# A change to a kernel

A Trainium2 kernel in Tile. Each change is traced through the code before it is run; then its result is given, and at the end why.

## The inputs

From the reference program:

~~~python
D_MODEL = 1024
BATCH = 1
SEQ = 1024
DEPTH = 1
CHUNK = 64
N_LEFT_CHUNKS = 8
BAND = (N_LEFT_CHUNKS + 1) * CHUNK
ATT_HEADS = 8
ATT_HEAD_DIM = 64
D_ATT = ATT_HEADS * ATT_HEAD_DIM
D_CONV = D_MODEL // 2
CONV_WIDTH = 3
MAX_REL = 128
N_REL = 2 * MAX_REL + 1
EPS = 1e-6
NEG_BIG = -1e30
IN_SIZES = (D_ATT, D_ATT, D_ATT, D_ATT, D_CONV, D_CONV, D_CONV, D_CONV, D_MODEL, D_MODEL)
IN_COLS = sum(IN_SIZES)
IN_SPLITS = tuple(int(s) for s in np.cumsum(IN_SIZES)[:-1])
N_MEM = 256
HEAD_DIM = 64
A_HEADS = 8
A_WIDTH = A_HEADS * HEAD_DIM
IDX_HEADS = 4
IDX_DIM = 64
TOPK_MAX = 256
B_HEADS = 4
B_VDIM = 2 * HEAD_DIM
B_WIDTH = B_HEADS * B_VDIM
MIX_WIDTH = A_WIDTH + B_WIDTH
IN_SIZES_2 = (A_WIDTH, HEAD_DIM, HEAD_DIM, IDX_HEADS * IDX_DIM, IDX_DIM, IDX_HEADS,
            2 * B_HEADS * HEAD_DIM, 2 * B_HEADS * HEAD_DIM, B_WIDTH)
IN_COLS_2 = sum(IN_SIZES_2)
X_HEADS = 4
X_HEAD_DIM = D_MODEL // X_HEADS
D_FF = 2816
CONV_W = 3
ROPE_THETA = 10000.0
Q_BLOCK = 128
def setup_inputs(seed=0):
    out = dict(first_inputs(seed))
    for name, value in second_inputs(seed + 1).items():
        if name != "x":
            out[name + "_2"] = value
    return out
def setup_inputs(seed=0):
    import zlib
    import numpy as np
    out = dict(_drawn_inputs(seed))
    spreads = {}
    factors = {'rel_bias': 6.65,
     'conv_b': 5.764,
     'g_mix_2': 2.784,
     'g_qa_2': 8.0,
     'g_ka_2': 8.0,
     'g_qb_2': 5.704,
     'g_kb_2': 5.765,
     'lam_k1_2': 8.0,
     'g_xattn_2': 8.0,
     'g_mem_2': 8.0,
     'g_xq_2': 8.0,
     'g_xk_2': 8.0,
     'g_ffn_2': 4.126,
     'conv_b_2': 5.611}
    for name, (base, spread) in spreads.items():
        noise = np.random.default_rng([zlib.crc32(name.encode()), seed]).standard_normal(out[name].shape)
        drawn = base * np.exp(spread * noise) if base else spread * noise
        out[name] = __import__('jax').numpy.asarray(drawn.astype(out[name].dtype))
    for name, factor in factors.items():
        out[name] = (out[name] * factor).astype(out[name].dtype)
    return out
~~~

## The kernel

This version passes the check below. Parts that the changes do not touch are left out, as marked.

~~~python
import math
from contextlib import ExitStack
from itertools import chain
import concourse.bass as bass
import concourse.tile as tile
from concourse import mybir
F32 = mybir.dt.float32
F32R = mybir.dt.float32r
I32 = mybir.dt.int32
BF16 = mybir.dt.bfloat16
U16 = mybir.dt.uint16
AF = mybir.ActivationFunctionType
OP = mybir.AluOpType
AX = mybir.AxisListType
PSUM = bass.MemoryType.PSUM
DRAM = bass.MemoryType.DRAM
EPS = 1e-6
NEG = -1e30
LOWEST = -1.0e38
BIG = 3.0e38
LAM_INIT = 0.8 - 0.6 * math.exp(-0.3 * 0)
GELU_C = math.sqrt(2.0 / math.pi)
GV = {}
# ... lines 24 to 28 left out
NGV = _o
BV = {}
# ... lines 31 to 34 left out
NBV = _o
def weave(main, fill, rate):
    m = f = 0.0
    alive = True
    for c in main:
        m += c
        while alive and f < rate * m:
            c2 = next(fill, None)
            if c2 is None:
                alive = False
            else:
                f += c2
    return fill
def later(tc, gen, n):
    while True:
        p = tc.cur_priority
        tc.cur_priority = p + n
        c = next(gen, None)
        tc.cur_priority -= n
        if c is None:
            return
        yield c
def iweave(main, fill, rate):
    m = f = 0.0
    alive = True
    for c in main:
        m += c
        yield c
        while alive and f < rate * m:
            c2 = next(fill, None)
            if c2 is None:
                alive = False
# ... lines 67 to 69 left out
def drain(*streams):
    for s in streams:
        for _ in s:
            pass
DEPTH = 2
LAG = 7
LAG2 = 7
GATE = 7
TURN = 2
SEL = range(3, 33)
class Kernel:
    BUFS = {"U": 32, "P": 6, "PT": 4, "wr": 1, "wh": 2, "wl": 2, "st": 24, "st2": 2, "S": 2, "T": 2, "A": 1, "D": 1}
    PS = ("S", "T", "A", "D")
    def __init__(self, ctx, tc, I, out, stop=None):
        self.tc, self.nc, self.I, self.out, self.stop = tc, tc.nc, I, out, stop
        self.n = 0
        self.sb = ctx.enter_context(tc.tile_pool(name="sb", bufs=1))
        self.ps = ctx.enter_context(tc.tile_pool(name="ps", bufs=1, space=PSUM))
        self.dr = ctx.enter_context(tc.tile_pool(name="dr", bufs=1, space=DRAM))
        self.ptags = ["P"]
        self.pn = 0
        self.clock = self.hist_next = 0.0
        self.hist = []
    def t(self, tag, shape, dt=F32, name=None):
        self.n += 1
        pool = self.ps if tag in self.PS else self.sb
        return pool.tile(shape, dt, tag=tag, name=f"{name or tag}{self.n}", bufs=self.BUFS[tag])
    def big(self, tag, dt=F32):
        return self.t(tag, [128, 1024], dt)
    def st(self, n=32, dt=F32):
        return self.t("st", [128, 32], dt)[:, :n]
    def const(self, shape, dt=F32, name=None):
        self.n += 1
        return self.sb.tile(shape, dt, tag=f"c{self.n}", name=f"{name}{self.n}", bufs=1)
    def act(self, out, in_, f=AF.Copy, **kw):
        return self.nc.scalar.activation(out, in_, f, **kw)
    def tt(self, out, a, b, op):
        return self.nc.vector.tensor_tensor(out, a, b, op=op)
    def stt(self, out, a, s, b, op0, op1):
        return self.nc.vector.scalar_tensor_tensor(out, a, s, b, op0=op0, op1=op1)
    def ts(self, out, a, s1, s2, op0, op1=None, **kw):
        if op1 is None:
            return self.nc.vector.tensor_scalar(out, a, s1, None, op0=op0, **kw)
        return self.nc.vector.tensor_scalar(out, a, s1, s2, op0=op0, op1=op1, **kw)
    def split(self, hi, lo, src, scale=None):
        if scale is None:
            self.act(hi, src)
            self.tt(lo, src, hi.bitcast(F32), OP.subtract)
        else:
            self.act(hi, src, scale=scale)
            self.stt(lo, src, scale, hi.bitcast(F32), OP.mult, OP.subtract)
    def after(self, ins, gate):
        if gate is not None:
            self.tc.add_manual_dep(ins.ins, gate.ins.name,
                                   mybir.DependencyInfo(mybir.DependencyClass.Sync, mybir.DependencyReason.DATA),
                                   reason="load no earlier than its place")
    def load(self, x, ap, gate=None):
        self.after(self.nc.sync.dma_start(x, ap), gate)
        return x
    def ago(self, ns):
        for t, ins in reversed(self.hist):
            if t <= self.clock - ns:
                return ins
        return self.hist[0][1]
    def droom(self):
        self.n += 1
        return self.dr.tile([128, 1024], F32, name=f"sp{self.n}", tag=f"sp{self.n}", bufs=1)
    def dspill(self, src):
        dt = self.droom()
        self.nc.gpsimd.dma_start(dt, src)
        return dt
    pre = {}
    def presplit(self, key, tag):
        ap = self.I[key[0]][key[1:]]
        x, hi = self.load(self.big(tag), ap, self.ago(6000)), self.big(tag, F32R)
        lo = x.bitcast(F32R)
        self.split(hi, lo, x)
        self.halves[key] = [self.dspill(v.bitcast(F32)) for v in (hi, lo)]
    def parts(self, key, tags=("wh", "wl"), gate=None):
        r = [self.t(t, [128, 1024], F32R) for t in tags]
        for x, d in zip(r, self.halves[key]):
            self.load(x.bitcast(F32), d, gate)
        return r
    def w(self, ap, tag="wr", gate=None):
        n = ap.shape[-1]
        raw = self.load(self.t(tag, [128, n]), ap, gate)
        hi = self.t("wh", [128, n], F32R)
        lo = self.t("wl", [128, n], F32R)
        self.act(hi, raw)
        self.tt(lo, raw, hi.bitcast(F32), OP.subtract)
        return hi, lo
    def mm(self, out, l, r, start, stop):
        self.last = self.nc.tensor.matmul(out, l, r, start=start, stop=stop, skip_group_check=True)
        self.clock += max(60.0, math.prod(r.shape[1:]) / (0.6 if l.dtype == F32 else 2.4))
        if self.clock > self.hist_next:
            self.hist.append((self.clock, self.last))
            self.hist_next = self.clock + 1000.0
        return self.last
    def mm3(self, out, lh, ll, rh, rl, start, stop):
        self.mm(out, lh, rh, start, False)
        self.mm(out, ll, rh, False, False)
        self.mm(out, lh, rl, False, stop)
    def dense(self, ps, w, x, half, wo=0, rot=0):
        wh, wl = w
        sl = slice(half * 512, half * 512 + 512)
        n = len(x)
        for k in range(n):
            kk = (k + rot) % n
            xh, xl = x[kk]
            c = wo + kk * 128
            self.mm3(ps, wh[:, c:c + 128], wl[:, c:c + 128], xh[:, sl], xl[:, sl], k == 0, k == n - 1)
    def dense_full(self, wap, x, w=None, wo=0, rot=0):
        if w is None:
            w = self.w(wap)
        ps = self.t("S", [128, 1024])
        for half in range(2):
            self.dense(ps[:, half * 512:half * 512 + 512], w, x, half, wo=wo, rot=rot)
        return ps
    def rsqrt(self, v, n):
        y = self.st(n)
        self.nc.gpsimd.tensor_tensor(y, v, self.mhalf[:, :n], op=OP.pow)
        return y
    def gts(self, out, a, s1, s2, op0, op1):
        return self.nc.gpsimd.tensor_scalar(out, a, s1, s2, op0=op0, op1=op1)
    def col_sums(self, acc, nt):
        ps = self.t("A", [128, 512])
        for j in range(nt):
            self.mm(ps[:, j:j + 1], acc[:, j * 128:j * 128 + 128], self.ones[:, 0:1], j == 0, j == nt - 1)
        return ps[:, :nt]
    def bcast(self, r, ps, n):
        for j in range(n):
            self.nc.tensor.transpose(ps[:, j * 128:j * 128 + 128], r[:, j:j + 1].to_broadcast([128, 128]), self.ident)
    def mean_rsqrt(self, ps, nt, inv):
        v = self.st(nt)
        self.ts(v, ps, inv, EPS, OP.mult, OP.add)
        return self.rsqrt(v, nt)
    def add_sq(self, acc, x, first, scale=None, pool=False):
        kw = {} if scale is None else {"scale": scale}
        if first:
            self.act(acc, x, AF.Square, **kw)
        else:
            sq = self.big("P")[:, :acc.shape[-1]]
            self.act(sq, x, AF.Square, **kw)
            if pool:
                self.nc.gpsimd.tensor_tensor(acc, acc, sq, op=OP.add)
            else:
                self.tt(acc, acc, sq, OP.add)
    def gv(self, name, k):
        return self.gvec[:, GV[name] + k:GV[name] + k + 1]
    def dump(self, tiles):
        for k, x in enumerate(tiles):
            self.nc.sync.dma_start(self.out[k], x)
        return True
    def dump_hl(self, pairs):
        for k, (hi, lo) in enumerate(pairs):
            x = self.big("P")
            self.tt(x, hi.bitcast(F32), lo.bitcast(F32), OP.add)
            self.nc.sync.dma_start(self.out[k], x)
        return True
    def setup(self):
        nc, I = self.nc, self.I
# ... lines 231 to 243 left out
        for b in range(31):
            nc.gpsimd.memset(self.pw[:, b:b + 1], 1 << b)
        self.ones = self.const([128, 1], name="ones")
        nc.gpsimd.memset(self.ones, 1.0)
        self.cs = self.const([128, 2, 8, 32], name="cs")
        self.neg = self.const([128, 1], name="neg")
# ... lines 250 to 252 left out
    def rope_base(self):
        pf = self.st(8)
        self.nc.vector.tensor_copy(pf, self.posi)
        v3 = lambda: self.big("PT")[:, :256].rearrange("p (t d) -> p t d", t=8)
        ang = v3()
        for t in range(8):
# ... lines 259 to 263 left out
        for s, (q, add) in enumerate(((0.25, math.pi / 2), (0.0, 0.0))):
            kk, rr = v3(), v3()
            self.ts(kk, ang, 1.0 / tp, q, OP.mult, OP.add)
            self.ts(kk, kk, 12582912.0, 12582912.0, OP.add, OP.subtract)
            self.stt(rr, kk, -c1, ang, OP.mult, OP.add)
            self.stt(rr, kk, -c2, rr, OP.mult, OP.add)
# ... lines 270 to 306 left out
    def mem_kv(self, d):
# ... lines 308 to 322 left out
        for h in range(4):
# ... lines 324 to 345 left out
            T = self.t("T", [128, 512])
# ... lines 347 to 356 left out
    def tok_weights(self, key, tag=None):
        ws = {}
        for kh in range(2):
# ... lines 360 to 367 left out
            self.act(hi, raw)
            self.tt(lo, raw, hi.bitcast(F32), OP.subtract)
            ws[kh] = hi, lo
        return ws
# ... lines 372 to 386 left out
        for kh, tt, ks in order:
# ... lines 388 to 400 left out
    def scores(self, S, w, q, khs, koff):
        n = 1 if w <= 512 else 2
        c = w // n
        v = S.rearrange("p (n x) -> p n x", n=2)[:, :n, :c]
        for b in range(n):
            for z, k in enumerate(khs):
                self.mm(v[:, b, :], q, k[:, koff + b * c:koff + b * c + c], z == 0, z == len(khs) - 1)
        return v, n, c
    def put_q(self, Q, src, cols, scale=None):
        for a in range(2):
            o, p = slice(64 * a, 64 * a + 64), slice(64 - 64 * a, 128 - 64 * a)
            if scale is None:
                self.act(Q[a][o, cols], src[o])
                self.tt(Q[a][p, cols], src[o], Q[a][o, cols].bitcast(F32), OP.subtract)
            else:
                self.act(Q[a][o, cols], src[o], scale=scale)
                self.stt(Q[a][p, cols], src[o], scale, Q[a][o, cols].bitcast(F32), OP.mult, OP.subtract)
    def move_q(self, Q, src, cols, scale=None):
        n = cols.stop - cols.start
        hi, dma = Q[0][:, cols], self.nc.sync.dma_start
        lo = self.big("PT")[:, :n].bitcast(F32R)
        self.split(hi, lo, src, scale)
        f = lambda x: x.bitcast(F32)
        dma(f(Q[1][0:64, cols]), f(hi[64:]))
        dma(f(Q[1][64:128, cols]), f(lo[64:]))
        dma(f(hi[64:]), f(lo[:64]))
    def put_k(self, K, src, cols):
        self.split(K[0][0][:, cols], K[0][1][:, cols], src)
        f = lambda x: x.bitcast(F32)
        for z in range(2):
            x, y = K[0][z][:, cols], K[1][z][:, cols]
            self.nc.sync.dma_start(f(y[0:64]), f(x[64:]))
            self.nc.sync.dma_start(f(y[64:]), f(x[64:]))
            self.nc.sync.dma_start(f(x[64:]), f(x[:64]))
    def soft(self, v, n, c, add, rs, scale=-1.0):
        tag = self.ptags[self.pn % len(self.ptags)]
        self.pn += 1
        P = self.big(tag)
        pv = P[:, :n * c].rearrange("p (n x) -> p n x", n=n)
        nm = self.st(1)
        self.nc.vector.tensor_tensor_reduce(pv, v, add.rearrange("p (n x) -> p n x", n=n), scale, BIG, OP.add, OP.min, nm)
        self.act(P[:, :n * c], P[:, :n * c], AF.Exp, scale=-1.0, bias=nm, accum_out=rs)
        return P
    def transposed(self, bl):
        T = self.t("T", [128, 512])
        for j, b in enumerate(bl):
            self.nc.tensor.transpose(T[:, j * 128:j * 128 + 128], b, self.ident)
        n = len(bl) * 128
        PT = self.t("PT", [128, 2, 512], F32R)
        self.split(PT[:, 0, :n], PT[:, 1, :n], T[:, :n])
        return PT
    def put_R(self, r):
        for half in range(2):
            ps = self.t("T", [128, 512])
            self.bcast(r[:, half * 4:half * 4 + 4], ps, 4)
            self.act(self.R[:, half * 512:half * 512 + 512], ps)
    def x_load(self, between):
        dst, xs, his, los = [], [], [], []
        for k in range(8):
# ... lines 460 to 462 left out
            his.append(self.act(hi, x, scale=g))
            los.append(self.stt(lo, x, g, hi.bitcast(F32), OP.mult, OP.subtract))
            dst.append((hi, lo))
            xs.append(x)
# ... lines 467 to 478 left out
    def v_heads(self, g, hn, small=False):
        V = [self.t("U", [128, 2, 4, 2, 64], F32R) for _ in range(4)]
        for t0, nt, ps in self.tok_group(lambda kh: self.I["wv1"][g, kh], hn, 256, small=small, inner=small):
            for t in range(t0, t0 + nt):
                d = V[t // 2][:, t % 2]
                self.split(d[:, :, 0], d[:, :, 1], ps[:, t - t0].rearrange("p (h d) -> p h d", h=4), scale=self.rx[:, t:t + 1])
        return V
    def times_R(self, ps, sl, tag="PT"):
        x = self.big(tag)[:, sl.start - sl.start:sl.stop - sl.start]
        self.tt(x, ps, self.R[:, sl], OP.mult)
        return x
    def qk_proj(self, pr, hn, res):
        Q = [self.big("U", F32R) for _ in range(2)]
# ... lines 492 to 498 left out
        K = [[self.big("U", F32R) for _ in range(2)] for _ in range(2)]
# ... lines 500 to 507 left out
    def qk_start(self, w, hn, res):
        Q = [self.big("U", F32R) for _ in range(2)]
        K = [[self.big("U", F32R) for _ in range(2)] for _ in range(2)]
# ... lines 511 to 538 left out
    def band_scores(self, h, g, Q, K, bias):
        Ps, rs, j0s = [], self.st(), []
        su = self.st()
        for u in range(2):
# ... lines 543 to 545 left out
            S = self.t("S", [128, 1024])
# ... lines 547 to 551 left out
    def band_out(self, h, g, V, at, Ps, rs, j0s):
# ... lines 553 to 562 left out
        O = self.t("A", [128, 512])
        first = True
        for b0 in range(0, len(blocks), 4):
            PT = self.transposed(blocks[b0:b0 + 4])
# ... lines 567 to 583 left out
    def band_pair(self, pr, QK, V, at):
        Q, K = QK
        todo = [(a, g) for a in range(2) for g in range(4)]
        bias, prev = {}, None
        def get_bias(a):
            h = 2 * pr + a
            b = self.big("P")[:, :640]
            self.load(b, self.I["biasT"][h], self.ago(3000))
            self.nc.gpsimd.memset(b[0:64, 576:640], NEG)
            self.nc.gpsimd.memset(b[64:128, 0:64], NEG)
            bias[a] = b
# ... lines 595 to 606 left out
    def block1(self):
        I = self.I
        self.gate = None
        self.R = self.const([128, 1024], name="R")
        w = [self.w(I["w1"][0])]
        hn = self.x_load(lambda: w.append(self.w(I["w1"][4], tag="P")))
        if self.stop == "hn":
            return self.dump_hl(hn)
# ... lines 615 to 618 left out
        V = {0: self.v_heads(0, hn, small=True)}
        V1 = [self.dspill(x.rearrange("p a b c d -> p (a b c d)").bitcast(F32)) for x in self.v_heads(1, hn)]
        def fill(p):
            if p:
                yield from self.z_gate(p - 1, hn, att, attg)
            if p < 3:
                yield from self.qk_proj(p + 1, hn, qk)
# ... lines 626 to 669 left out
    def rms1(self):
        v = self.v12 = self.st(24)
        self.ts(v[:, :8], self.col_sums(self.acc12[0], 8), 1.0 / 1024, EPS, OP.mult, OP.add)
        self.nc.vector.reciprocal(v[:, 16:24], v[:, :8])
    def rms2(self):
        v = self.v12
        self.r1 = self.const([128, 8], name="r1")
        self.r12 = self.const([128, 8], name="r12")
        self.stt(v[:, 8:16], self.col_sums(self.acc12[1], 8), 1.0 / 1024, v[:, 16:24], OP.mult, OP.mult)
        self.ts(v[:, 8:16], v[:, 8:16], EPS, None, OP.add)
        r = self.rsqrt(v[:, :16], 16)
        self.nc.vector.tensor_copy(self.r1, r[:, :8])
        self.tt(self.r12, r[:, :8], r[:, 8:], OP.mult)
    def rope_tab(self, g):
        t = self.t("PT", [128, 2, 8, 64])
        for half in range(2):
# ... lines 686 to 691 left out
            else:
                gb = lambda q: self.bvec[:, None, BV[g] + 32 * q:BV[g] + 32 * q + 32].to_broadcast([128, 8, 32])
                self.tt(t[:, 0, :, d], c, gb(half), OP.mult)
                self.stt(t[:, 1, :, d], s, sg, gb(1 - half), OP.mult, OP.mult)
        return t
    def rope(self, ps, t0, nt, nh, tab, outs, norm=False, rq=None):
        nc = self.nc
        v4 = lambda x: x[:, :64 * nt * nh].rearrange("p (t h d) -> p t h d", t=nt, h=nh)
        raw, a, b = v4(self.big("P")), v4(self.big("P")), v4(self.big("P"))
        for t in range(nt):
# ... lines 702 to 712 left out
        A = tab[:, 0, t0:t0 + nt][:, :, None, :].to_broadcast([128, nt, nh, 64])
        self.tt(a, raw, A, OP.mult)
        for z in range(2):
            d, e = slice(32 * z, 32 * z + 32), slice(32 - 32 * z, 64 - 32 * z)
            B = tab[:, 1, t0:t0 + nt, d][:, :, None, :].to_broadcast([128, nt, nh, 32])
# ... lines 718 to 726 left out
    def v_split(self, ps, t0, nt, dst):
        for t in range(nt):
            self.split(dst[:, t, 0], dst[:, t, 1], ps[:, t], scale=self.r12[:, t0 + t:t0 + t + 1])
    def mixer(self):
        nc, I = self.nc, self.I
# ... lines 732 to 739 left out
        nlam = self.nlam = self.const([128, 1], name="nlam")
        self.tt(nlam, lam[:, 3:4], lam[:, 2:3], OP.subtract)
        self.ts(nlam, nlam, -LAM_INIT, None, OP.add)
        tab_i, tab_k = self.rope_tab(None), self.rope_tab("ka")
        wi = self.const([128, 8, 4], name="wi")
        KI = [self.big("U", F32R) for _ in range(2)]
        KA = [self.big("U", F32R) for _ in range(2)]
        VA = self.big("U", F32R)
        todo = [("w2i",)] + [(n, g) for n in ("w2q", "w2k", "w2v", "w2a") for g in range(2)]
        ready = [self.first]
        def ahead():
            while todo and len(ready) < 2:
                ready.append(self.tok_weights(todo.pop(0), "U" if len(todo) % 2 else None))
            return ready.pop(0)
        ws = ahead()
        for t0, nt, ps in self.tok_group(None, hn2, 196, ws=ws, mid={(2, 0): self.rms1, (2, 3): self.rms2}):
# ... lines 756 to 758 left out
            for K, c, tab, nm in ((KI, 0, tab_i, False), (KA, 64, tab_k, True)):
                ko = self.big("P")[:, :256].rearrange("p (t h d) -> p t h d", t=4, h=1)
                self.rope(ps[:, :, c:c + 64], t0, nt, 1, tab, [(ko, slice(0, 1))], norm=nm)
                T = self.t("T", [128, 512])
# ... lines 763 to 769 left out
        QI = [self.big("U", F32R) for _ in range(4)]
        ws = ahead()
        for t0, nt, ps in self.tok_group(None, hn2, 256, ws=ws):
            qo = self.big("P")
            self.rope(ps, t0, nt, 4, tab_i, [(qo.rearrange("p (t h d) -> p t h d", t=4, h=4), slice(0, 4))])
            for pr in range(2):
                T = self.t("T", [128, 512])
# ... lines 777 to 784 left out
        for i in x:
            self.SC[i] = x[i][:, :(i + 1) * 128]
        half = lambda t, n: t[:, n:].bitcast(BF16)
        self.SH = {2: half(x[3], 512)[:, :384], 4: half(x[3], 512)[:, 384:1024], 3: half(x[5], 768)}
        def index():
            for i in range(7, 1, -1):
                w = (i + 1) * 128
                sc = self.SC[i]
                for h in range(4):
                    S = self.t("S", [128, 1024])
# ... lines 795 to 811 left out
        def some(n):
            for _ in range(n):
                if steps:
                    self.topk_step(steps.pop(0))
        rqb = self.const([128, 8, 8], name="rqb")
        rqa = self.const([128, 8, 8], name="rqa")
        QB, KB, QA, VB = {}, {}, {}, {}
# ... lines 819 to 851 left out
        def mask(i):
            if not um:
                um.append((self.t("U", [128, 2048], BF16), [0]))
            u, c = um[-1]
            w = (i + 1) * 128
            if c[0] + w > 2048:
                um.append((self.t("U", [128, 2048], BF16), [0]))
                u, c = um[-1]
            self.M[i] = u[:, c[0]:c[0] + w]
            c[0] += w
# ... lines 862 to 868 left out
        def select():
            while steps:
                some(1)
                yield 1
            for _ in fin:
                yield 1
# ... lines 875 to 882 left out
        OB = []
# ... lines 884 to 887 left out
        def dsa_begin():
            for z in range(2):
                KA.append(self.big("U", F32R))
                self.load(KA[z].bitcast(F32), kas[z], self.ago(2000))
            VA.append(self.big("U", F32R))
            self.load(VA[0].bitcast(F32), vas, self.ago(2000))
            for i in range(2):
                Q[i] = self.dsa_prep(i, QA)
        def attention():
            yield from self.diff(qk0, QB, KB, VB, rqb, OB, sel, {(3, 4): dsa_begin})
            self.ptags = ["P"] * 6 + ["U"] * 4
            self.pn = 0
            yield from self.dsa(Q, QA, KA, VA[0], rqa, OA, sel)
# ... lines 901 to 937 left out
    ACT_TILES = (5, 6, 7)
    def topk_init(self):
        nc = self.nc
        C = self.const([128, 6], I32, name="C")
# ... lines 942 to 950 left out
        F = self.st(6, I32)
# ... lines 952 to 963 left out
    def counts(self, SD):
        C, cnt, lim = self.tk
        for i in range(2, 8):
            w, j = (i + 1) * 128, i - 2
            if i in self.ACT_TILES:
                self.act(self.junk["a"][:, :w], self.SC[i], AF.Sign, scale=-1.0, bias=C[:, j:j + 1].bitcast(F32),
                         accum_out=cnt[:, j:j + 1])
            else:
                self.nc.vector.tensor_scalar(self.junk["d"][:, :w], SD[i], C[:, j:j + 1].bitcast(F32), None,
                                             op0=OP.is_lt, op1=OP.add, accum_out=cnt[:, j:j + 1])
    def topk_step(self, b):
        C, cnt, lim = self.tk
        self.counts(self.SH if b >= 16 else self.SC)
        g = self.st(6, I32)
        nxt = C
        if b:
            nxt = self.Cn
            self.nc.gpsimd.tensor_tensor(nxt, C, self.step[:, b - 1], op=OP.add)
        self.tt(g, cnt, lim, OP.is_gt)
        self.stt(C, g, b, nxt, OP.logical_shift_left, OP.bitwise_xor)
    def topk_final(self):
        nc = self.nc
        C = self.tk[0]
        for i in range(2, 8):
# ... lines 988 to 1007 left out
            yield 1
            nc.vector.tensor_tensor_scan(cu, self.ones.to_broadcast([128, w]), e1, 0.0, OP.mult, OP.add)
            yield 1
            if i in self.ACT_TILES:
# ... lines 1012 to 1018 left out
    def diff_prep(self, h, qd, kd):
        Q = [self.big("U", F32R) for _ in range(2)]
        K = [[self.big("U", F32R) for _ in range(2)] for _ in range(2)]
        for src, isq in ((qd, True), (kd, False)):
            x = self.load(self.big("U"), src, self.ago(6000))
            for half in range(2):
                T = self.t("T", [128, 512])
# ... lines 1026 to 1034 left out
    def diff_scores(self, h, i, Q, K, rqb):
# ... lines 1036 to 1039 left out
        for m in range(2):
            S = self.t("S", [128, 1024])
# ... lines 1042 to 1049 left out
    def diff_out(self, h, i, e1, st, VB, Y, ss):
        O = self.t("A", [128, 512])
        last = None
        for j0 in list(range(0, i + 1, 4)) + [None]:
            cur = None
            if j0 is not None:
                js = range(j0, min(j0 + 4, i + 1))
                T = self.t("T", [128, 512])
# ... lines 1058 to 1060 left out
                PT = self.big("PT")
# ... lines 1062 to 1064 left out
                yield len(js) * 109
            if last is not None:
                js, PT = last
                for j in js:
                    c = (j % 4) * 256 + (h % 2) * 128
                    self.mm(O[:, :128], PT[:, (j % 4) * 128:(j % 4) * 128 + 128], VB[j // 4][:, c:c + 128], j == 0, j == i)
                yield len(js) * 218
            last = cur
        y = Y[:, i * 128:i * 128 + 128]
        self.act(y, O[:, :128], scale=st[:, 0:1])
        sq = self.t("st2", [128, 256])[:, :128]
        self.act(sq, y, AF.Square, accum_out=ss[:, i:i + 1])
    def diff_end(self, Y, ss):
        self.gts(ss, ss, 1.0 / 128, EPS, OP.mult, OP.add)
        r = self.rsqrt(ss, 8)
        self.gts(r, r, 1.0 - LAM_INIT, 1.0, OP.mult, OP.mult)
        Y3 = Y.rearrange("p (t d) -> p t d", t=8)
        self.nc.gpsimd.tensor_tensor(Y3, Y3, r[:, :, None].to_broadcast([128, 8, 128]), op=OP.mult)
        return Y3
    def diff_turn(self, Y3, OB):
        hi, lo = self.big("U", F32R), self.big("U", F32R)
        for half in range(2):
            T = self.t("T", [128, 512])
            for t in range(4):
                self.nc.tensor.transpose(T[:, t * 128:t * 128 + 128], Y3[:, half * 4 + t], self.ident)
            cols = slice(half * 512, half * 512 + 512)
            self.split(hi[:, cols], lo[:, cols], T)
        OB.append((hi, lo))
    def diff(self, qk0, QB, KB, VB, rqb, OB, sel, at):
# ... lines 1094 to 1096 left out
        for h, i in [(h, i) for h in range(4) for i in range(8)] + [(None, None)] * DEPTH:
            if h is not None:
# ... lines 1099 to 1102 left out
                if n in SEL:
                    next(sel, None)
                    next(sel, None)
                yield 1500
            if len(ahead) > DEPTH or h is None and ahead:
# ... lines 1108 to 1122 left out
    def dsa_prep(self, i, QA):
        qx = self.big("U")[:, :512]
        for h2 in range(4):
            self.load(qx[:, h2 * 128:h2 * 128 + 128], QA[h2][:, i * 128:i * 128 + 128], self.ago(5000))
        T = self.t("T", [128, 512])
        for pr in range(4):
            self.nc.tensor.transpose(T[:, pr * 128:pr * 128 + 128], qx[:, pr * 128:pr * 128 + 128], self.ident)
        Qt = self.big("U", F32R)
        Q = [Qt[:, :512], Qt[:, 512:]]
        self.move_q(Q, T, slice(0, 512))
        return Q
    def dsa_scores(self, i, a, Q, KA, rqa, res):
# ... lines 1135 to 1137 left out
        for pr in range(4):
            h = 2 * pr + a
            S = self.t("S", [128, 1024])
# ... lines 1141 to 1146 left out
    def dsa_out(self, i, a, Ps, rs, VA, OA):
        O = self.t("A", [128, 512])
        last = None
        for j in range(i + 2):
            cur = None
            if j <= i:
                cur = j, self.transposed([P[:, j * 128:j * 128 + 128] for P in Ps])
                yield 436
            if last is not None:
                j, PT = last
                for s in range(2):
                    self.mm(O, VA[:, j * 128:j * 128 + 128], PT[:, s], j == 0 and s == 0, j == i and s == 1)
                yield 436
            last = cur
        R = self.t("T", [128, 512])
        self.bcast(rs, R, 4)
# ... lines 1163 to 1169 left out
    def dsa(self, Q, QA, KA, VA, rqa, out, sel):
        OA = [self.big("U") for _ in range(4)]
        res = {}
        prev = None
        for i, a in [(i, a) for i in range(8) for a in range(2)] + [(None, None)]:
            A = iter(()) if i is None else self.dsa_scores(i, a, Q[i], KA, rqa, res)
            B = iter(()) if prev is None else self.dsa_out(*prev, *res.pop(prev), VA, OA)
# ... lines 1177 to 1182 left out
            if a == 0 and i is not None and i < 7:
                if i < 6:
                    Q[i + 2] = self.dsa_prep(i + 2, QA)
                while len(self.M) < min(i + 2, 6):
                    next(sel)
            prev = None if i is None else (i, a)
        for pr in range(4):
# ... lines 1190 to 1193 left out
            out.append((hi, lo))
    def cross_q(self, h, hn, res):
        q, sqs = [], []
        for c in range(2):
            hi, lo = self.big("U", F32R), self.big("U", F32R)
            sq = self.big("PT")
            w = self.w(self.I["wxq"][2 * h + c])
            for half in range(2):
                sl = slice(half * 512, half * 512 + 512)
                ps = self.t("DA"[half], [128, 512])
                self.dense(ps, w, hn, half)
                self.split(hi[:, sl], lo[:, sl], ps)
                self.act(sq[:, sl], ps, AF.Square)
                yield 5200
            q.append((hi, lo))
            sqs.append(sq)
        self.tt(sqs[0], sqs[0], sqs[1], OP.add)
        v = self.st(8)
        self.tt(v, self.col_sums(sqs[0], 8), self.r3[:, 8:], OP.mult)
        self.ts(v, v, 1.0 / 256, EPS, OP.mult, OP.add)
        r = self.rsqrt(v, 8)
        rr = self.const([128, 16], name="rr")
        self.stt(rr[:, 0:8], r, 1.0 / 16, self.r3[:, :8], OP.mult, OP.mult)
        self.ts(rr[:, 8:16], rr[:, 0:8], -1.0, None, OP.mult)
        res[h] = (q, rr)
        yield 500
    def cross_att(self, h, q, rr, out):
        km, vm = self.big("U", F32R), self.big("U", F32R)
        self.load(km.bitcast(F32), self.kmem[h], self.ago(8000))
        self.load(vm.bitcast(F32), self.vmem[h], self.ago(8000))
        km = km.rearrange("p (c s d) -> p c s d", c=2, s=2)
        vm = vm.rearrange("p (t s d) -> p t s d", t=2, s=2)
        o = [self.big("U") for _ in range(2)]
        for half in range(2):
            Pv = self.big("P").rearrange("p (i x) -> p i x", i=4)
            S = self.t("S", [128, 1024])
            st = self.st()
            for u in range(4):
                i = half * 4 + u
                isl = slice(i * 128, i * 128 + 128)
                for c in range(2):
                    qh, ql = q[c]
                    self.mm3(S[:, u * 256:u * 256 + 256], qh[:, isl], ql[:, isl], km[:, c, 0], km[:, c, 1],
                             c == 0 and u % 2 == 0, c == 1)
            self.nc.vector.reduce_max(st[:, 0:4], S.rearrange("p (i x) -> p i x", i=4), axis=AX.X)
            self.tt(st[:, 4:8], st[:, 0:4], rr[:, 8 + half * 4:12 + half * 4], OP.mult)
            for u in range(4):
                i = half * 4 + u
                self.act(Pv[:, u], S[:, u * 256:u * 256 + 256], AF.Exp, scale=rr[:, i:i + 1], bias=st[:, 4 + u:5 + u],
                         accum_out=st[:, 8 + u:9 + u])
            self.nc.vector.reciprocal(st[:, 12:16], st[:, 8:12])
            self.tt(Pv, Pv, st[:, 12:16][:, :, None].to_broadcast([128, 4, 256]), OP.mult)
            yield 2600
            PT = [self.transposed([Pv[:, u, t * 128:t * 128 + 128] for u in range(4)]) for t in range(2)]
            for c in range(2):
                O = self.t("T", [128, 512])
                for t in range(2):
                    self.mm3(O, vm[:, t, 0, c * 128:c * 128 + 128], vm[:, t, 1, c * 128:c * 128 + 128],
                             PT[t][:, 0], PT[t][:, 1], t == 0, t == 1)
                self.act(o[c][:, half * 512:half * 512 + 512], O)
            yield 3500
        out += o
    A = {}
    def cross(self):
        I = self.I
        self.A = {}
        qs, out = {}, []
        drain(self.cross_q(0, self.hn3, qs))
        for h in range(4):
            fill = self.cross_q(h + 1, self.hn3, qs) if h < 3 else iter(())
            drain(weave(self.cross_att(h, *qs[h], out), fill, 2.2))
            drain(fill)
        res = []
        for k in range(8):
            hi, lo = self.big("U", F32R), self.big("U", F32R)
            self.split(hi, lo, out[k])
            res.append((hi, lo))
        acc = self.R
        self.h2, self.B, xg = [None] * 8, [None] * 4, {}
        for n, d in enumerate((0, 4, 1, 5, 2, 6, 3, 7)):
            x = self.load(self.big("U"), self.h1[d], self.ago(8000))
            if d < 7:
                ps = self.dense_full(I["wxo"][d], res)
            else:
                wh, wl = self.w(I["wxo"][d])
                self.left_x(0, I["wf1"][22], "wr")
                self.left = self.left_y(0, I["wf1"][0], "P", True)
                next(self.left)
                ps = self.t("S", [128, 1024])
                for k in range(8):
                    for half in range(2):
                        sl, c = slice(half * 512, half * 512 + 512), slice(k * 128, k * 128 + 128)
                        self.mm3(ps[:, sl], wh[:, c], wl[:, c], res[k][0][:, sl], res[k][1][:, sl], k == 0, k == 7)
                last = self.last_operands(xg[3], x, ps)
                self.B[3] = dict([next(last)])
                self.B[2] = dict(self.operands(xg[2], lambda: xg[6]))
                self.B[3].update([next(last)])
            if d < 7:
                self.tt(x, x, ps, OP.add)
                xg[d] = self.big("P")
                self.act(xg[d], x, scale=self.gv("ffn", d))
                self.add_sq(acc, x, n == 0)
                self.h2[d] = self.dspill(x)
            if d in (4, 5):
                self.B[d - 4] = dict(self.operands(xg[d - 4], lambda: xg[d]))
        if self.stop == "h2":
            return self.dump(self.h2)
        def rest():
            self.B[3].update(last)
            self.add_sq(acc, x, False)
            self.h2[7] = self.dspill(x)
        self.rest = rest
    def operands(self, x, y):
        h = [slice(0, 512), slice(512, 1024)]
        u = self.big("U", F32R)
        self.split(u[:, h[0]], u[:, h[1]], x[:, h[0]])
        yield "11", (u[:, h[0]], u[:, h[1]])
        y = y()
        one, two = self.big("PT"), self.big("PT")
        self.tt(one[:, h[0]], x[:, h[1]], x[:, h[0]], OP.subtract)
        self.tt(one[:, h[1]], y[:, h[1]], x[:, h[1]], OP.subtract)
        self.tt(two[:, h[0]], y[:, h[1]], one[:, h[0]], OP.subtract)
        self.tt(two[:, h[1]], y[:, h[0]], two[:, h[0]], OP.subtract)
        for v, names in ((y, ("21", "22")), (two, ("T2", "N4")), (one, ("T1", "T3"))):
            hi, lo = self.big("U", F32R), self.big("U", F32R)
            self.split(hi, lo, v)
            for n, c in zip(names, h):
                yield n, (hi[:, c], lo[:, c])
    def last_operands(self, x, y, ps):
        h = [slice(0, 512), slice(512, 1024)]
        u = self.big("U", F32R)
        self.split(u[:, h[0]], u[:, h[1]], x[:, h[0]])
        yield "11", (u[:, h[0]], u[:, h[1]])
        one, two = self.big("PT"), self.big("PT")
        def pair():
            return self.big("U", F32R), self.big("U", F32R)
        def put(v, hl, c, name):
            self.split(hl[0][:, c], hl[1][:, c], v[:, c])
            return name, (hl[0][:, c], hl[1][:, c])
        self.tt(one[:, h[0]], x[:, h[1]], x[:, h[0]], OP.subtract)
        ones = pair()
        yield put(one, ones, h[0], "T1")
        z, zs = self.big("P"), pair()
        for c in h:
            self.tt(y[:, c], y[:, c], ps[:, c], OP.add)
            self.act(z[:, c], y[:, c], scale=self.gv("ffn", 7))
        yield put(z, zs, h[0], "21")
        self.tt(two[:, h[0]], z[:, h[1]], one[:, h[0]], OP.subtract)
        twos = pair()
        yield put(two, twos, h[0], "T2")
        self.tt(one[:, h[1]], z[:, h[1]], x[:, h[1]], OP.subtract)
        yield put(one, ones, h[1], "T3")
        self.tt(two[:, h[1]], z[:, h[0]], two[:, h[0]], OP.subtract)
        yield put(two, twos, h[1], "N4")
        yield put(z, zs, h[1], "22")
    def left_x(self, f, ap, tag="U"):
        x = self.load(self.big(tag), ap)
        hi, lo = self.t("wh", [128, 1024], F32R), self.t("wl", [128, 1024], F32R)
        self.split(hi, lo, x)
        h = [slice(0, 512), slice(512, 1024)]
        self.A[f] = {n: (hi[:, c], lo[:, c]) for n, c in zip(("11", "12"), h)}, x
    def left_y(self, f, ap, tag="U", early=False):
        A, x = self.A[f]
        h = [slice(0, 512), slice(512, 1024)]
        def add(v, names, tags):
            hi, lo = [self.t(n, [128, 1024], F32R) for n in tags]
            self.split(hi, lo, v)
            A.update((n, (hi[:, c], lo[:, c])) for n, c in zip(names, h))
        y = self.load(self.big(tag), ap)
        s12, s4 = self.big(tag), self.junk["d"].bitcast(F32) if early else self.big(tag)
        tt = (lambda o, a, b, op: self.nc.gpsimd.tensor_tensor(o, a, b, op=op)) if early else self.tt
        tt(s12[:, h[0]], y[:, h[0]], y[:, h[1]], OP.add)
        tt(s12[:, h[1]], s12[:, h[0]], x[:, h[0]], OP.subtract)
        if early:
            tt(s4, x[:, h[1]], s12[:, h[1]], OP.subtract)
            tt(y[:, h[0]], x[:, h[0]], y[:, h[0]], OP.subtract)
        add(s12, ("S1", "S2"), ("PT", "PT") if early else ("wh", "wl"))
        yield
        if not early:
            tt(y[:, h[0]], x[:, h[0]], y[:, h[0]], OP.subtract)
            tt(s4[:, h[0]], x[:, h[1]], s12[:, h[1]], OP.subtract)
        add(y, ("S3", "22"), ("wh", "wl") if early else ("PT", "PT"))
        u = self.big("PT", F32R)
        self.split(u[:, h[0]], u[:, h[1]], s4[:, h[0]])
        A["S4"] = u[:, h[0]], u[:, h[1]]
    def product(self, out, A, name, start):
        left, right = {"P1": ("11", "11"), "P2": ("12", "21"), "P3": ("S4", "22"), "P4": ("22", "N4"),
                       "P5": ("S1", "T1"), "P6": ("S2", "T2"), "P7": ("S3", "T3")}[name]
        lh, ll = A[left]
        for k in range(4):
            rh, rl = self.B[k][right]
            c = slice(k * 128, k * 128 + 128)
            self.mm3(out, lh[:, c], ll[:, c], rh, rl, start and k == 0, k == 3)
    def gates(self, attg):
        nc, I, R = self.nc, self.I, self.R
        h = [slice(0, 512), slice(512, 1024)]
        s2 = self.cs.rearrange("p s t d -> p (s t d)")
        s3 = self.junk["d"].bitcast(F32)
        w1, self.A, self.B, self.halves = I["w1"], {}, [None] * 4, {}
        early = [(n, g, kh) for n in ("w2q", "w2k", "w2v", "w2a") for g in range(2) for kh in range(2)]
        early = self.early = early + [("wkv", z, x, kh) for x in range(4) for z in range(2) for kh in range(2)]
        Y, M, TH, CV = {}, {}, {}, {}
        def normed(x, k):
            if k < 4:
                self.stt(x, x, self.gv("norm", k), R, OP.mult, OP.mult)
            else:
                self.act(x, x, scale=self.gv("norm", k))
                nc.gpsimd.tensor_tensor(x, x, R, op=OP.mult)
            return x
        for j in range(4):
            x, y = [self.load(self.big("P"), I["xT"][j + 4 * z], self.ago(8000)) for z in range(2)]
            w = self.w(I["wao"][j])
            if j == 0:
                self.B[j] = dict(self.operands(normed(x, j), lambda: normed(y, j + 4)))
            if j == 0:
                ps = [self.t("S", [128, 1024]) for _ in range(2)]
                for k in range(4):
                    for z in range(2):
                        c = slice(z * 512 + k * 128, z * 512 + k * 128 + 128)
                        for half in range(2):
                            self.mm3(ps[z][:, h[half]], w[0][:, c], w[1][:, c], attg[k][0][:, h[half]],
                                     attg[k][1][:, h[half]], k == 0, k == 3)
            else:
                ps = [self.dense_full(None, attg, w=w, wo=z * 512) for z in range(2)]
            if j:
                ops = self.operands(normed(x, j), lambda: normed(y, j + 4))
                self.B[j] = dict(ops if j < 3 else [next(ops) for _ in range(3)])
            for z in range(2):
                d = Y[2 * j + z] = self.droom()
                for half, y in enumerate((s2, s3)):
                    self.act(y, ps[z][:, h[half]])
                    nc.sync.dma_start(d[:, h[half]], y)
        def sig_mid(n, g, a, c):
            self.act(a[:, h[0]], c, AF.Tanh, scale=0.5)
        def att_fin(n, g, a):
            self.act(a[:, h[1]], a[:, h[1]], AF.Tanh, scale=0.5)
            self.act(g, g, AF.Tanh, scale=0.5)
            for d, x in ((2 * n + 1, a), (2 * n, g)):
                y = self.load(self.big("P"), Y[d], self.ago(8000))
                self.stt(y, x, 1.0, y, OP.add, OP.mult)
                M[d] = self.dspill(y)
        def u_mid(n, g, a, c):
            self.tt(a[:, h[0]], c, g[:, h[0]], OP.mult)
        def u_fin(n, g, a):
            d = (n - 4) // 2
            self.tt(a[:, h[1]], a[:, h[1]], g[:, h[1]], OP.mult)
            t = CV[d] = self.big("P")
            cw = lambda j: self.gvec[:, GV["cw1"] + 4 * j + d:GV["cw1"] + 4 * j + d + 1]
            self.act(t, a, AF.Identity, scale=cw(2), bias=self.gv("cb1", d))
            self.stt(t[:, 1:], a[:, :1023], cw(1), t[:, 1:], OP.mult, OP.add)
            self.stt(t[:, 2:], a[:, :1022], cw(0), t[:, 2:], OP.mult, OP.add)
        def z_mid(n, g, a, c):
            t = CV["th"] = self.big("P")
            self.act(t[:, h[0]], c, AF.Tanh, scale=0.5)
            self.stt(t[:, h[0]], t[:, h[0]], 1.0, c, OP.add, OP.mult)
        def z_fin(n, g, a):
            d, t = (n - 5) // 2, CV["th"]
            self.act(t[:, h[1]], a[:, h[1]], AF.Tanh, scale=0.5)
            self.stt(t[:, h[1]], t[:, h[1]], 1.0, a[:, h[1]], OP.add, OP.mult)
            self.tt(t, t, CV[d], OP.mult)
            self.tt(t, t, g, OP.mult)
            CV[d] = self.dspill(t)
        def conv_fin(n, g, a):
            self.act(a[:, h[1]], a[:, h[1]], AF.Tanh, scale=0.5)
            self.act(g, g, AF.Tanh, scale=0.5)
            for d, x in ((2 * (n - 12) + 1, a), (2 * (n - 12), g)):
                TH[d] = x if d >= 6 else self.dspill(x)
# ... lines 1461 to 1464 left out
        def begin(n):
            c = self.t("S", [128, 512])
            s1 = self.big("wr")[:, h[0]]
            A = self.A[n][0]
            self.product(c, A, "P1", True)
            self.act(s1, c)
            return n, A, c, s1
        def end(n, A, c, s1):
            mid, fin = todo[n][2:]
            T = self.t("T", [128, 512])
# ... lines 1475 to 1495 left out
        def conv_in(d):
            t = self.load(self.big("P"), CV[d], self.ago(8000))
            hi, lo = self.big("U", F32R), self.big("U", F32R)
            self.split(hi, lo, t, scale=0.5)
            return hi, lo
        self.left_x(0, w1[28], "wr")
        cur = begin(0)
        left = self.left_y(0, w1[29], "P")
        next(left)
        self.B[3].update(ops)
        drain(left)
        for n in range(16):
# ... lines 1508 to 1517 left out
        def ahead(j):
            if j < 0:
                return None
            for d in (2 * j, 2 * j + 1):
                M[d] = self.load(self.big("U"), M[d], self.ago(8000))
                if d < 6:
                    TH[d] = self.load(self.big("U"), TH[d], self.ago(8000))
            return self.w(I["wco"][j])
# ... lines 1526 to 1540 left out
    def ffn(self):
        nc, I, R = self.nc, self.I, self.R
# ... lines 1543 to 1546 left out
        def begin(f):
            c = self.t("S", [128, 512])
            s1 = self.big("wr")[:, h[0]] if f else s2
            A = self.A[f][0]
            self.product(c, A, "P1", True)
            self.act(s1, c)
            return f, A, c, s1
        norm = []
        def end(f, A, c, s1, following):
            cw = lambda j: self.gvec[:, GV["cw2"] + 22 * j + f:GV["cw2"] + 22 * j + f + 1]
            T = self.t("T", [128, 512])
            g, a = self.big("P"), self.big("P")
# ... lines 1559 to 1583 left out
            self.act(a, t, AF.Square)
            self.act(a, a, AF.Identity, scale=0.044715, bias=self.ones)
            self.tt(a, a, t, OP.mult)
            self.act(a, a, AF.Tanh, scale=GELU_C)
# ... lines 1588 to 1591 left out
        def chunk(q, c, tag="P"):
            w = self.w(I["wf2"][c, q])
            fs = []
            for f in (2 * c, 2 * c + 1):
                x = self.load(self.big(tag), spill[f], self.ago(12000))
                fs.append((self.big("U", F32R), self.big("U", F32R)))
                self.split(*fs[-1], x, scale=0.5)
            return w, fs
        with self.tc.manual_schedule(engines={mybir.EngineType.PE}):
# ... lines 1601 to 1603 left out
            for f in range(22):
# ... lines 1605 to 1607 left out
                else:
                    ready = chunk(0, 0, "PT")
                cur = end(*cur, lambda: begin(f + 1) if f < 21 else None)
        todo = [(q, c) for q in range(2) for c in range(11)]
        for n, (q, c) in enumerate(todo):
# ... lines 1613 to 1633 left out
def build(ctx, tc, I, out, stop=None):
    k = Kernel(ctx, tc, I, out, stop)
    k.setup()
    if stop == "rope":
        k.rope_base()
        k.nc.sync.dma_start(out[0, :, :512].rearrange("p (s t d) -> p s t d", s=2, t=8), k.cs)
        return
    if k.block1() or k.mixer() or k.cross():
        return
    k.ffn()
def pack_stat(w, per=1):
    import numpy as np
    K, M = w.shape
    a = w.reshape(K // 128, 128, M // (128 * per), per, 128).transpose(2, 1, 3, 0, 4)
    return np.ascontiguousarray(a).reshape(M // (128 * per), 128, -1)
def pack_mov(w, n=256):
    import numpy as np
    K, M = w.shape
    a = w.reshape(2, 4, 128, M // n, n).transpose(3, 0, 2, 1, 4)
    return np.ascontiguousarray(a).reshape(M // n, 2, 128, 4 * n)
FREQ = [1.0, 0.7498942017555237, 0.5623413324356079, 0.4216965138912201, 0.3162277638912201, 0.23713736236095428,
# ... lines 1655 to 1660 left out
def layout(inp):
# ... lines 1662 to 1667 left out
    r["pos"] = c(a["positions_2"].reshape(8, 128).T)
    col = lambda v: v.reshape(-1, 128).T
    r["gv"] = c(np.concatenate([
        col(a["norm_g"][0]), col(a["final_norm_g"]), col(a["g_mix_2"][0]), col(a["g_xattn_2"][0]), col(a["g_mem_2"][0]),
# ... lines 1672 to 1699 left out
def kernel(**inputs):
# ... lines 1701 to 1706 left out
    I = {n: nc.dram_tensor(f"in_{n}", arrays[f"in_{n}"].shape, mybir.dt.from_np(arrays[f"in_{n}"].dtype),
                           kind="ExternalInput").ap() for n in [k[3:] for k in arrays]}
    out = nc.dram_tensor("out_0", (8, 128, 1024), F32, kind="ExternalOutput").ap()
# ... lines 1710 to 1715 left out
~~~

## The check

Each version is built for the chip and then run in the instruction-level simulator with its race detector on. The run must end, and the outputs must be finite and agree with the reference within bounds. A version can fail by a data race, a semaphore race, a deadlock, NaN or inf, wrong values, a read of memory that it has not written, or a refusal by the build. The simulator fills memory that was never written with NaN and refuses most reads of bytes that still belong to an earlier tile. Tile gives a tile its slot at its first write; tiles of one tag take their slots in the order in which the code first writes them, while other ready work may be reordered; a deadlock over slots is found when the kernel is built. The race detector takes semaphore waits and drains, with what follows from them, as order. Queue order serves between TensorE's matmuls and transposes, except in the row-tile case below; on another engine it does not order a compute instruction's write after an earlier compute instruction's read, whatever the distance. It also counts as data races, when nothing orders them, two engines on one PSUM bank and 32-partition quadrant, reads included; two matmuls from different row tiles of one tiling mode into one bank and quadrant; and two Pool instructions in which different Q7 cores both read or both write the same 16 partitions, the cores being counted from each operand's start partition. A wait on an engine's compute instruction covers its earlier compute instructions. Most reads of SBUF or PSUM bytes last written under another tensor's name are refused, padding included.

## Change 1, to the kernel above

~~~diff
--- before.py
+++ after.py
@@ -1286,8 +1286,11 @@
                         self.mm3(ps[:, sl], wh[:, c], wl[:, c], res[k][0][:, sl], res[k][1][:, sl], k == 0, k == 7)
                 last = self.last_operands(xg[3], x, ps)
                 self.B[3] = dict([next(last)])
-                self.B[2] = dict(self.operands(xg[2], lambda: xg[6]))
-                self.B[3].update([next(last)])
+                ops = self.operands(xg[2], lambda: xg[6])
+                self.B[2] = dict(next(ops) for _ in range(5))
+                for _ in range(2):
+                    self.B[3].update([next(last)])
+                self.B[2].update(ops)
             if d < 7:
                 self.tt(x, x, ps, OP.add)
                 xg[d] = self.big("P")
@@ -1331,8 +1334,6 @@
             self.split(hl[0][:, c], hl[1][:, c], v[:, c])
             return name, (hl[0][:, c], hl[1][:, c])
         self.tt(one[:, h[0]], x[:, h[1]], x[:, h[0]], OP.subtract)
-        ones = pair()
-        yield put(one, ones, h[0], "T1")
         z, zs = self.big("P"), pair()
         for c in h:
             self.tt(y[:, c], y[:, c], ps[:, c], OP.add)
@@ -1341,6 +1342,8 @@
         self.tt(two[:, h[0]], z[:, h[1]], one[:, h[0]], OP.subtract)
         twos = pair()
         yield put(two, twos, h[0], "T2")
+        ones = pair()
+        yield put(one, ones, h[0], "T1")
         self.tt(one[:, h[1]], z[:, h[1]], x[:, h[1]], OP.subtract)
         yield put(one, ones, h[1], "T3")
         self.tt(two[:, h[1]], z[:, h[0]], two[:, h[0]], OP.subtract)
~~~

### Trace

1. The diff, hunk by hunk.
 - Hunk 1 (`cross`, d == 7): B[2]'s generator `ops` is advanced five times, `last` twice, then `ops` is finished. Tags: U, PT, P.
 - Hunk 2 (`last_operands`): the T1 `pair()` and `put` leave their place before `z`.
 - Hunk 3: the same two lines return after the "T2" yield. No PSUM bank, shape or index changes.

2. What do five steps of `ops` cover? `operands` yields "11"; then the pair ("21", "22") for `y`; then ("T2", "N4") for `two`; then ("T1", "T3") for `one`. Five `next` calls give 11, 21, 22, T2, N4. The generator stops before the third `hi, lo = self.big("U", F32R), self.big("U", F32R)`. All writes to its `one` and `two` are done, and `two` has been read by its split. `one` still has a reader to come: `self.split(hi, lo, v)` on the third trip, which runs only at `self.B[2].update(ops)`.

3. What do the two steps of `last` cover? Its "11" step stopped before any PT tile was written. The first step writes `one[:, h[0]]`, then `y`, `z`, and the split of `z` for "21" into `zs`. The second executes `self.tt(two[:, h[0]], z[:, h[1]], one[:, h[0]], OP.subtract)`, the first write of its `two`, then the split into `twos` for "T2". `one[:, h[0]]` is written before `two` reads it, so moving T1 leaves no value unwritten. Its keys T1, T3, N4 and 22 come from `self.B[3].update(last)` in `rest`, so every key name still arrives.

4. P slots: `"P": 6`. Live around z are left_y's `y` and `s12`, xg[2], xg[6], xg[3], and `z`: six. z's last slot was already used in that way, and `s12` is released by its own split. This closes by count.

5. PT slots: `"PT": 4`. Before `last`, `next(self.left)` ran `left_y(..., "P", True)`, where `add(s12, ("S1", "S2"), ("PT", "PT") if early ...)` writes two PT tiles, hi and lo. They are kept in `self.A[0]` and read by `product` as P5 ("S1", "T1") and P6 ("S2", "T2"). `product` loops k over all four B entries, so P5 needs B[2]["T1"] and B[3]["T1"]. Those two slots therefore cannot be freed before T1 of both exists. The lines of `end` that call P5 are left out, but the operand table above fixes what it reads.

6. Slots by hand, in first-write order: S hi takes slot 0, S lo slot 1, ops.one slot 2, ops.two slot 3. ops.two is released after the T2/N4 split, so last.one gets slot 3. last.two then finds 0 and 1 held by S1/S2, 2 by ops.one, and 3 by last.one, which has T1 and T3 still to feed. The only slot that may open is 2.

7. Can slot 2 open while last.two waits? It needs the third `ops` split, whose source is ready. Other ready work may be reordered, so could that split go ahead? Its outputs are two U tiles. In code, U tiles are first written in the order zs, twos, then the third `ops` pair. Tiles of one tag take their slots in that order, so the third pair must come after twos hi. twos hi is written by `self.act(hl[0][:, c], v[:, c])` from last.two. Free U slots do not help, because the order binds, not the number.

8. The ring: last.two waits for ops.one's slot; ops.one's release waits for the third `ops` split; that split's U tiles wait for twos; twos waits for last.two. Does the older order contain it? There B[2] was completed before last.one was written, so both ops PT slots were free, and 2 + 2 = 4 fitted. The ring is new.

9. Could a semaphore or race fault come sooner? The added steps use the same ACT and DVE operand kinds in SBUF, with `ps` in PSUM read by DVE as formerly; Tile tracks these dependencies. Nothing of that kind is met, since allocation fails while the kernel is built.

10. Forecast: the slot ring of steps 6 to 8 does not depend on timing and is met at build. The residual doubt is whether an omitted line alters the PT count; none printed does. A deadlock over slots is expected.

Verdict before the run: it deadlocks (chance of passing: 6 in 100).

### Result

The version deadlocked.

~~~text
DeadlockException: Deadlock detected!
Tile PT3181_16587 (needed by I-16598, InstTensorTensor from kernel.py::107) is waiting for a slot of tag 'PT' of pool 'sb' (bufs=4); all of that tag's slots are held by PT3169_16513, PT3170_16514, PT3174_16572, PT3180_16586.
If the tiles on a line above must be live at the same time, raise bufs= for their tag or give some of them another tag.
  line 1713, in kernel: with _tile.TileContext(nc) as tc, ExitStack() as ctx:
~~~

## Trying a fix

Steps 6 to 8 found it: waiting PT3181 is `last_operands`' `two`; PT3169/PT3170 are S1/S2, PT3174 is `operands`' `one`, PT3180 the other `one`. `two` needs a slot outside PT; P has room, since `s12`, `xg[2]` and `xg[6]` end without it.

~~~diff
--- before.py
+++ after.py
@@ -1328,5 +1328,5 @@
         self.split(u[:, h[0]], u[:, h[1]], x[:, h[0]])
         yield "11", (u[:, h[0]], u[:, h[1]])
-        one, two = self.big("PT"), self.big("PT")
+        one, two = self.big("PT"), self.big("P")
         def pair():
             return self.big("U", F32R), self.big("U", F32R)
~~~

PT then holds S1, S2 and both `one` tiles: exactly four. In P, `y`, `xg[3]`, `z` and `two` make four of six once the older readers finish, and none of those waits for `twos`. The shape is unchanged, so no space is added. The risk is P pressure before `rest` finishes N4, or a U order in left-out lines of `ffn`; `sq`, or `g` and `a`, would still fit by count. Chance of passing: 84 in 100.

The patched version passed the check.

The run confirms that a slot outside PT opens the ring and that no second fault showed; it was not run on a chip. The patch cures the fault for the check and keeps the whole change. It gives up one P slot until the N4 split. Where `rest` runs lies in left-out lines, so the P counts there were a guess. Finishing `ops` before "T2" is another place.

## Why change 1 failed

The deciding rule is the check's: tiles of one tag are first written in code order, so the third `ops` split cannot take its U pair before `twos`, however many U slots are free. The passing kernel was protected because it finished `operands` before the first PT write of `last`.

On a chip. The build stops while the instructions are being ordered, so no program exists and nothing reaches a chip.

The trace in hindsight. Steps 5 to 8 decided it and hold. Step 4 is false: "Live around z are ... six". By z's first write, the code has already placed every reader of `s12`, xg[2] and xg[6], so only `left_y`'s `y`, xg[3] and z still have later readers: three. Its "already used in that way" is also false: the former code wrote z only after B[2] was complete. The harmless conclusion stands, and the patched version rests on that spare room in P. Step 5 inferred the use of P5 and P6 in `end`, whose lines are left out; the message settles that both S1/S2 slots were held.

To carry over. When two generators sharing a small tag are interleaved, list at each pause which tiles still owe a reader, and check whether that reader's own output tiles come, in code order, after a tile of their own tag whose first write waits, directly or through what it reads, for the held slot.
